# A change to a kernel

A Trainium2 kernel in raw Bass. Each change is traced through the code before it is run; then its result is given, and at the end why.

## The inputs

From the reference program:

~~~python
D_MODEL = 1024
BATCH = 1
SEQ = 512
DEPTH = 1
HEAD_DIM = 64
SWA_HEADS = 8
SWA_KV_HEADS = 2
SWA_WINDOW = 128
DSA_HEADS = 8
DSA_KV_RANK = 128
IDX_HEADS = 8
IDX_DIM = 64
IDX_TOPK_MAX = 256
DSA_QBLOCK = 128
REL_BUCKETS = 32
REL_MAX_DIST = 128
N_SELF_HEADS = SWA_HEADS + DSA_HEADS
MEM_LEN = 256
MEM_HEADS = 4
MEM_HEAD_DIM = D_MODEL // MEM_HEADS
D_FF = 4 * D_MODEL
DN_ALPHA = (2.0 * DEPTH) ** 0.25
DN_BETA = (8.0 * DEPTH) ** -0.25
LN_EPS = 1e-5
NEG_INF = -1e30
IN_SPLITS = (SWA_HEADS * HEAD_DIM,
             SWA_KV_HEADS * HEAD_DIM,
             SWA_KV_HEADS * HEAD_DIM,
             DSA_HEADS * HEAD_DIM,
             DSA_KV_RANK,
             IDX_HEADS * IDX_DIM,
             IDX_DIM,
             IDX_HEADS)
D_IN = sum(IN_SPLITS)
MIX_WIDTH = (SWA_HEADS + DSA_HEADS) * HEAD_DIM
DEPTH_2 = 2
NUM_MIXERS = 4
RMS_EPS = 1e-6
ROPE_THETA = 500000.0
ATTN_BLOCK = 128
SSM_D_INNER = 2 * D_MODEL
SSM_HEAD_DIM = 64
SSM_D_STATE = 128
SSM_N_GROUPS = 8
def setup_inputs(seed=0):
    out = dict(first_inputs(seed))
    for name, value in second_inputs(seed + 1).items():
        if name != "x":
            out[name + "_2"] = value
    return out
def setup_inputs(seed=0):
    import zlib
    import numpy as np
    out = dict(_drawn_inputs(seed))
    spreads = {}
    factors = {'ln_emb_b': 3.269,
     'b_in': 5.532,
     'swa_sinks': 8.0,
     'dsa_kv_norm_g': 7.299,
     'idx_k_ln_g': 5.038,
     'idx_k_ln_b': 8.0,
     'b_o': 4.535,
     'ln1_b': 3.667,
     'xa_bq': 8.0,
     'xa_bkv': 7.695,
     'xa_bo': 4.431,
     'ln2_b': 3.874,
     'b_up': 7.208,
     'b_down': 5.194,
     'ln3_b': 3.869,
     'final_norm_w_2': 2.852,
     'ssm_conv_b_2': 2.93,
     'ssm_D_2': 6.553,
     'ssm_norm_w_2': 3.889,
     'mla_q_norm_w_2': 8.0,
     'mla_kv_norm_w_2': 8.0}
    for name, (base, spread) in spreads.items():
        noise = np.random.default_rng([zlib.crc32(name.encode()), seed]).standard_normal(out[name].shape)
        drawn = base * np.exp(spread * noise) if base else spread * noise
        out[name] = __import__('jax').numpy.asarray(drawn.astype(out[name].dtype))
    for name, factor in factors.items():
        out[name] = (out[name] * factor).astype(out[name].dtype)
    return out
~~~

## The kernel

This version passes the check below. Parts that the changes do not touch are left out, as marked.

~~~python
import concourse.bass as bass
from concourse import mybir
from contextlib import ExitStack
from collections import deque
import numpy as np
F32 = mybir.dt.float32
F32R = mybir.dt.float32r
ACT = mybir.ActivationFunctionType
ALU = mybir.AluOpType
AX = mybir.AxisListType.X
T, D = 512, 1024
ALPHA = 2.0 ** 0.25
EPS1, EPS2 = 1e-5, 1e-6
# ... lines 14 to 100 left out
def column_list():
# ... lines 102 to 113 left out
    return [vec("ln_emb_g", D, same), vec("ln_emb_b", D, same), ("b_in", 16, b_in), vec("b_o", D), vec("ln1_g", D),
# ... lines 115 to 118 left out
            vec("ssm_conv_b_2", 4096), ("ssm_D", 16, per_head), vec("ssm_norm_w_2", 2048),
            vec("mla_q_norm_w_2", 384), vec("mla_kv_norm_w_2", 256), pad32("ssm_dt_bias_2"), pad32("ssm_A_log_2")]
NCOL = sum(n for _, n, _ in column_list())
# ... lines 122 to 124 left out
NROW = sum(n for _, n, _ in row_list())
def constants():
    i = np.arange(128)
    f = np.float32
    ident = np.eye(128, dtype=f)
    tri = (i[:, None] <= i[None, :]).astype(f)
    stri = (i[:, None] > i[None, :]).astype(f)
    causal = np.where(i[None, :] <= i[:, None], 0, NEG).astype(f)
    flip = ident[::-1].copy()
# ... lines 134 to 138 left out
    cst = np.concatenate([ident, tri, stri, causal, flip, cos4, sin4], axis=1)
# ... lines 140 to 149 left out
class Ring:
    def __init__(self, bufs):
        self.free = deque((b, ()) for b in bufs)
    def take(self):
        return self.free.popleft()
    def give(self, buf, *after):
        self.free.append((buf, after))
def program(nc, xT, memT, wall, cols, rows, cst, hot, table, wuk, wuv, out, scr):
    ctx = ExitStack()
    with ctx:
        queues = {"pe": [], "act": [], "dve": [], "pool": [], "sp": []}
        sems = {q: ctx.enter_context(nc.semaphore("s_" + q)) for q in ("pe", "act", "dve", "pool")}
        count = {q: 0 for q in queues}
        passed = {q: {} for q in queues}
        engines = {"pe": nc.tensor, "act": nc.scalar, "dve": nc.vector, "pool": nc.gpsimd, "sp": nc.sync}
        def wait(q, deps):
            for d in deps:
                if isinstance(d, list):
                    wait(q, d)
                elif d is not None and passed[q].get(d[0].name, 0) < d[1]:
                    passed[q][d[0].name] = d[1]
                    queues[q].append(lambda d=d: engines[q].wait_ge(d[0], d[1]))
        def op(q, fn, deps=(), inc=True):
# ... lines 173 to 176 left out
            count[q] += 1
            queues[q].append(lambda: fn().then_inc(sems[q], 1))
            return (sems[q], count[q])
        def act(o, i, func, deps=(), bias=0.0, scale=1.0, accum=None):
            if accum is None:
                return op("act", lambda: nc.scalar.activation(o, i, func, bias=bias, scale=scale), deps)
            return op("act", lambda: nc.scalar.activation(o, i, func, bias=bias, scale=scale, accum_out=accum), deps)
        def tt(o, a, b, f, deps=(), q="dve"):
            return op(q, lambda: engines[q].tensor_tensor(o, a, b, f), deps)
        def ts(o, a, s1, s2, f1, f2=None, deps=(), q="dve"):
            if f2 is None:
                return op(q, lambda: engines[q].tensor_scalar(o, a, s1, None, f1), deps)
            return op(q, lambda: engines[q].tensor_scalar(o, a, s1, s2, f1, f2), deps)
        def stt(o, a, s, b, f1, f2, deps=()):
            return op("dve", lambda: nc.vector.scalar_tensor_tensor(out=o, in0=a, scalar=s, in1=b, op0=f1, op1=f2), deps)
        def copy(o, i, deps=(), q="dve"):
            if q == "act":
                return act(o, i, ACT.Copy, deps)
            return op(q, lambda: engines[q].tensor_copy(o, i), deps)
        def rsqrt(o, i, eps, deps, scale=1.0):
            e = epst[0:o.shape[0], 0 if eps == EPS1 else 1:][:, 0:1]
            t = act(o, i, ACT.Ln, [deps, t_eps], bias=e, scale=scale)
            return act(o, o, ACT.Exp, [t], scale=-0.5)
        def mm(o, l, r, start, stop, deps=(), inc=False):
            return op("pe", lambda: nc.tensor.matmul(o, l, r, start=start, stop=stop, skip_group_check=True), deps, inc)
        def tr(o, i, deps=(), inc=False):
            k = i.shape[0]
            return op("pe", lambda: nc.tensor.transpose(o, i, ident[0:k, 0:k]), deps, inc)
        def dma(o, i, sem, deps=(), q="sp"):
            wait(q, deps)
            queues[q].append(lambda: engines[q].dma_start(o, i).then_inc(sem, 16))
            dcount[sem.name] = dcount.get(sem.name, 0) + 16
            return (sem, dcount[sem.name])
        dcount = {}
        def sem(name):
            return ctx.enter_context(nc.semaphore(name))
        base = 16512
        top = [base]
        def sb(name, shape, dt=F32, at=None):
            n = 4
            for s in shape[1:]:
                n *= s
            off = top[0] if at is None else at
            if at is None:
                top[0] += (n + 31) // 32 * 32
            assert off + n <= 229344, (name, off + n)
            return nc.alloc_sbuf_tensor_at(name, shape, dt, offset=off)
        raw = [sb(f"raw{i}", [128, UNIT]) for i in range(NRAW)]
        whi = [sb(f"whi{i}", [128, UNIT], F32R) for i in range(NSPL)]
        wlo = [sb(f"wlo{i}", [128, UNIT], F32R) for i in range(NSPL)]
        x_at = top[0]
        XH = sb("XH", [128, 8, T], F32R)
        XL = sb("XL", [128, 8, T], F32R)
        b_at = top[0]
        BH = sb("BH", [128, 8, T], F32R)
        BL = sb("BL", [128, 8, T], F32R)
# ... lines 233 to 238 stand in the diff
        on256 = sb("on256", [128, 128])
        on1 = sb("on1", [128, 128])
        b2 = sb("b2", [128, 8, 4])
        epst = sb("epst", [128, 2])
        tmps = [sb(f"tmp{i}", [128, T]) for i in range(4)]
        stat_at = top[0]
        rstd = sb("rstd", [128, T])
        ssum = sb("ssum", [128, T])
        kv_at = top[0]
        KM = sb("KM", [128, 8, 256])
        VM = sb("VM", [128, 2, D])
        phase_base = top[0]
        tmp = Ring([t[:, :] for t in tmps])
        banks = Ring([ctx.enter_context(nc.psum_tensor(f"ps{i}", [128, 512], F32)) for i in range(8)])
        def f32(ap):
            return ap.bitcast(F32)
        colat = {}
        o = 0
        for name, n, _ in column_list():
            colat[name] = o
            o += n
        def col(name, k=0):
            return C[:, colat[name] + k:colat[name] + k + 1]
        rowat = {}
        o = 0
        for name, n, _ in row_list():
# ... lines 265 to 269 left out
        units = [(k, w) for k, w, _ in weight_units()]
        offs = [0]
        for _, w in units:
# ... lines 273 to 277 left out
        at = [0]
# ... lines 279 to 283 left out
        def split_unit(u):
# ... lines 285 to 288 left out
            a = act(h_, r_, ACT.Copy, [landed[u], used_tok.get(u - NSPL)])
            b = tt(l_, r_, f32(h_), ALU.subtract, [landed[u], a, used_tok.get(u - NSPL)], q=split_on[0])
            split_tok[u] = [a, b]
            load_unit(u + NRAW, [a, b])
        def unit(key, ahead=0):
            u = at[0] + ahead
# ... lines 295 to 297 left out
        def unit_done(tok):
            used_tok[at[0]] = tok
            at[0] += 1
            split_unit(at[0] + NSPL - 1)
        def project(key, tiles, K, rhs, rtok, evac, n=T, ends=()):
# ... lines 303 to 305 left out
            for m in range(tiles):
                bank, free = banks.take()
                o_ = bank[:, 0:n]
                c = slice(128 * m, 128 * m + 128)
# ... lines 310 to 319 left out
        def run(*gens):
            for g in gens:
                for _ in g:
                    pass
        def chain(*gens):
            for g in gens:
                yield from g
        def weave(main, side, ratio=1.0):
            due, on = 0.0, True
            for _ in main:
                due += ratio
                while due >= 1 and on:
                    due -= 1
                    on = next(side, "end") != "end"
            run(side)
        def staged(items, whole=True):
            items = list(items)
            live = deque()
            while items or live:
                if items:
                    live.append(items.pop(0))
                for g in list(live):
                    if next(g, "end") == "end":
                        live.remove(g)
                    elif not whole:
                        yield
                if whole:
                    yield
# ... lines 348 to 353 left out
        HOT = sb("HOT", [33, 768 + 16], at=pb)
        RR = sb("RR", [8, 768], at=pb + 3200)
        BIAS = sb("BIAS", [128, 16, 256])
        BFL = sb("BFL", [128, 16, 256], at=pb + 16384)
        MEM = sb("MEM", [128, 8, 256], at=b_at)
        MH = sb("MH", [128, 8, 256], F32R, at=b_at + 8192)
        ML = sb("ML", [128, 8, 256], F32R, at=b_at + 16384)
# ... lines 361 to 370 left out
        t_kt = dma(KT[:, :], cst[:, 0:640], s_k)
        t_rows = dma(RW[:, :], rows, s_k)
        t_kt = t_rows
        t_on = op("pool", lambda: nc.gpsimd.memset(on1k[:, :], 1.0 / 1024))
        t_on = op("pool", lambda: nc.gpsimd.memset(on256[:, :], 1.0 / 256))
        t_on = op("pool", lambda: nc.gpsimd.memset(on1[:, :], 1.0))
        t_eps = op("pool", lambda: nc.gpsimd.memset(epst[:, 0:1], EPS1))
        t_eps = op("pool", lambda: nc.gpsimd.memset(epst[:, 1:2], EPS2))
# ... lines 379 to 382 left out
        for i in range(2):
            ks = slice(4 * i, 4 * i + 4)
            th = act(MH[:, ks, :], MEM[:, ks, :], ACT.Copy, [t_mem[i]])
            tl = tt(ML[:, ks, :], MEM[:, ks, :], f32(MH[:, ks, :]), ALU.subtract, [t_mem[i], th])
# ... lines 387 to 391 left out
        for j, (b, b_next) in enumerate([("ln_emb_b", "b_o"), ("ln1_b", "xa_bo"), ("ln2_b", "b_down")]):
            t_b2 = stt(b2[:, :, j], C[:, colat[b]:colat[b] + 8], ALPHA, C[:, colat[b_next]:colat[b_next] + 8],
                       ALU.mult, ALU.add, [t_c])
# ... lines 395 to 409 left out
        def relative_tiles(tb):
            for i in range(8):
                bank, free = banks.take()
                t = mm(bank[:, :], flip, BFL[:, 2 * i:2 * i + 2, :], True, True, [tb, t_kt, list(free)], inc=True)
# ... lines 414 to 416 left out
        ALL, HALF = slice(0, T), (slice(0, 256), slice(256, T))
        rts = [[None] * 8 for _ in range(2)]
        def halves(hs):
            return (0, 1) if hs is ALL else (HALF.index(hs),)
        def pending():
            xts = [[[] for _ in range(8)] for _ in range(2)]
            return xts, [[xts[0][k], xts[1][k]] for k in range(8)]
        def add_up(k, tok, prev, hs, q):
# ... lines 425 to 427 left out
            return tt(ssum[:, hs], a, R[:, k, hs], ALU.add, [tok, prev, t_on], q=q)
        def layer_norm(hs, total, g, b, alpha, b2j, xfree, xts, keep=False):
# ... lines 430 to 434 left out
            vbank, vfree = banks.take()
            for k in range(8):
                t_d = stt(R[:, k, hs], bank[:, 0:w], -1.0, R[:, k, hs], ALU.mult, ALU.add,
                          [t_m, [rts[h][k] for h in halves(hs)], total])
                buf, bfree = tmp.take()
                t_s = act(buf[:, 0:w], R[:, k, hs], ACT.Square, [t_d, list(bfree)])
                t_v = mm(vbank[:, 0:w], on1k[:, :], buf[:, 0:w], k == 0, k == 7, [t_s, list(vfree)], inc=True)
                tmp.give(buf, t_v)
# ... lines 443 to 445 left out
            t_r = rsqrt(rstd[:, hs], vbank[:, 0:w], EPS1, [t_v])
            banks.give(vbank, t_r)
            yield
            for k in range(8):
                t_n = stt(R[:, k, hs], R[:, k, hs], col(g, k), rstd[:, hs], ALU.mult, ALU.mult, [t_r, t_c, t_v])
                if keep:
                    t_r2 = act(R[:, k, hs], R[:, k, hs], ACT.Identity, [t_n], bias=col(b, k))
                else:
                    t_h = act(XH[:, k, hs], R[:, k, hs], ACT.Identity, [t_n, xfree], bias=col(b, k))
                    t_l = stt(XL[:, k, hs], R[:, k, hs], col(b, k), f32(XH[:, k, hs]), ALU.add, ALU.subtract,
                              [t_n, t_h, xfree])
                    for h in halves(hs):
                        xts[h][k].extend([t_h, t_l])
# ... lines 459 to 463 left out
        def rms_norm(hs, w_, koff, xfree, xts, dest=None):
            w = hs.stop - hs.start
            h, = halves(hs)
            vbank, vfree = banks.take()
            for k in range(8):
                buf, bfree = tmp.take()
                t_s = act(buf[:, 0:w], R[:, k, hs], ACT.Square, [rts[h][k], list(bfree)])
                t_v = mm(vbank[:, 0:w], on1k[:, :], buf[:, 0:w], k == 0, k == 7, [t_s, list(vfree)], inc=True)
                tmp.give(buf, t_v)
                if k % 3 == 2:
                    yield
            t_r = rsqrt(rstd[:, hs], vbank[:, 0:w], EPS2, [t_v])
            banks.give(vbank, t_r)
            yield
            for k in range(8):
                if dest is not None:
                    dest(k, hs, t_r)
                else:
                    buf, bfree = tmp.take()
                    t_n = stt(buf[:, 0:w], R[:, k, hs], col(w_, koff + k), rstd[:, hs], ALU.mult, ALU.mult,
# ... lines 484 to 490 left out
        def residual(total, m0, hs=ALL):
# ... lines 492 to 599 left out
        for _ in range(4):
# ... lines 601 to 605 left out
        top[0] = pb + 16384
        QA = sb("QA", [128, 4, T])
# ... lines 608 to 615 left out
        IQ = sb("IQ", [128, 4, T], at=b_at)
        IKn = sb("IKn", [128, 4, 128], at=b_at + 16384)
        QB = sb("QB", [128, 4, T], at=b_at + 8192)
# ... lines 619 to 647 left out
        e, t2 = into(lambda m: IQ[:, 2 + m, :], 2)
# ... lines 649 to 655 left out
        def by_token():
# ... lines 657 to 667 left out
            buf, bfree = tmp.take()
# ... lines 669 to 706 left out
        def index_scores():
            for n in range(1, 4):
                N = 128 * (n + 1)
                S = SC[n - 1][:, :]
                t_p = None
                for h in range(8):
# ... lines 713 to 716 left out
                    buf, bfree = tmp.take()
# ... lines 718 to 727 left out
        def highest(n):
            S, t_p = SC[n - 1][:, :], score_t[n]
            for r_ in range(16):
                t8 = op("dve", lambda: nc.vector.max(m8[:, :], S), [t_p])
# ... lines 732 to 736 left out
        def rest():
            e, t = into(lambda m: QA[:, m, :], 6)
            yield from project("qa", 2, 8, x_rhs, xt, e)
            e, t1 = into(lambda m: QA[:, 2 + m, :], 8)
# ... lines 741 to 755 left out
            e, t1 = into(lambda m: QB[:, 2 + m, :], 14)
# ... lines 757 to 759 left out
        main, norms, scores = rest(), by_token(), index_scores()
# ... lines 761 to 768 left out
        for _ in range(6):
# ... lines 770 to 778 left out
        def softmax(L, deps, small, sink=None):
            m, nm, sm, es = (small[:, 4 * i:4 * i + 4] for i in range(4))
            t = op("dve", lambda: nc.vector.tensor_reduce(m, L, AX, ALU.max), deps)
            t2 = None
# ... lines 783 to 785 left out
            if sink is not None:
                t2 = tt(es, sink, nm, ALU.add, [t])
                t2 = act(es, es, ACT.Exp, [t2])
            for h in range(4):
                t3 = act(L[:, h, :], L[:, h, :], ACT.Exp, [t], bias=nm[:, h:h + 1], accum=sm[:, h:h + 1])
            return [t2, t3]
        def divide(L, t, small, sink=None):
            sm, es = small[:, 8:12], small[:, 12:16]
# ... lines 794 to 812 left out
        def swa(n, g):
# ... lines 814 to 820 left out
            L = lg[:, :, 0:w]
# ... lines 822 to 836 left out
            if (n, g) == (3, 1):
                swa_done.extend([(sems["pe"], count["pe"]), (sems["dve"], count["dve"])])
# ... lines 839 to 865 left out
        def dsa(n, g):
            N = 128 * (n + 1)
# ... lines 868 to 870 left out
            for b in range(2):
                bank, free = banks.take()
                pr = slice(64 * b, 64 * b + 64)
# ... lines 874 to 877 left out
                t = act(ql[:, b:b + 3:2, :], bank[:, 0:256].rearrange("p (a s) -> p a s", a=2), ACT.Copy,
# ... lines 879 to 885 left out
            L = lg[:, :, 0:N]
# ... lines 887 to 889 left out
            for a in range(4):
# ... lines 891 to 893 left out
                if n == 0:
                    t = tt(L[:, a, :], bank[:, 0:N], BIAS[:, h, 128:256], ALU.add, [tq, rel_ready[15], list(lfree), mv_done if n > 1 else None])
                else:
                    buf, bfree = tmp.take()
                    tb = tt(buf[:, 0:256], BIAS[:, h, :], SC[n - 1][:, near:N], ALU.add,
                            [sel_t[n], rel_ready[15], list(bfree)], q="pool")
                    if near:
                        stt(L[:, a, 0:near], bank[:, 0:near], BIAS[:, h, 0:1], SC[n - 1][:, 0:near], ALU.add, ALU.add,
                            [tq, sel_t[n], list(lfree), mv_done if n > 1 else None])
                    t = tt(L[:, a, near:N], bank[:, near:N], buf[:, 0:256], ALU.add, [tq, tb, list(lfree), mv_done if n > 1 else None])
                    tmp.give(buf, t)
# ... lines 905 to 923 left out
        proj_done = (sems["pe"], count["pe"])
        swa_done, mv_done = [], []
        def both(a, b):
            live = [a, b]
            while live:
                for g in list(live):
                    if next(g, "end") == "end":
                        live.remove(g)
                yield
        def rounds(items):
            def step(i):
                if 0 <= i < len(items):
                    next(items[i], None)
# ... lines 937 to 943 left out
        def values_then():
            yield from memory_values()
            mv_done.append((sems["pe"], count["pe"]))
        blocks = [(n, g) for n in range(4) for g in range(2)]
        attention = rounds([swa(n, g) for n, g in blocks] + [dsa(n, g) for n, g in blocks])
        next(attention)
        next(attention)
        weave(attention, both(values_then(), chain(second, highest(3))), 1.8)
        for i in range(4):
# ... lines 953 to 956 left out
            th = act(BH[:, 4 + i, :], bank[:, :], ACT.Copy, [t])
            tl = tt(BL[:, 4 + i, :], bank[:, :], f32(BH[:, 4 + i, :]), ALU.subtract, [t, th])
            banks.give(bank, tl, th)
            mix_t[4 + i] = [th, tl]
        attn_done = [(sems[q], count[q]) for q in ("pe", "act", "dve", "pool")]
        tot = [None, None]
        for m in range(2):
            run(project("wo", 2, 8, b_rhs, mix_t, residual(tot, 2 * m)))
        xfree = (sems["pe"], count["pe"])
# ... lines 966 to 968 left out
        top[0] = pb
# ... lines 970 to 974 left out
        def evac_q(u_):
            def evac(m, ps, tok):
                t = act(QX[:, 2 * u_ + m, :], ps, ACT.Identity, [tok, attn_done], bias=col("xa_bq", 2 * u_ + m))
# ... lines 978 to 981 left out
        for u_ in range(2, 4):
            run(project("xq", 2, 8, x_rhs, xt, evac_q(u_)))
        bfree_t = (sems["pe"], count["pe"])
# ... lines 985 to 987 left out
        def cross(h):
            P = PX[:, h % 2]
# ... lines 990 to 1001 left out
            t = ts(nm, m, -1.0 / 16, None, ALU.mult, None, [t_m, px_free[h % 2]])
            yield
            for n in range(4):
                t3 = act(P[:, n, :], bks[n // 2][:, 256 * (n % 2):256 * (n % 2) + 256], ACT.Exp, [t, px_free[h % 2]],
                         bias=nm[:, n:n + 1], scale=1.0 / 16, accum=sm[:, n:n + 1])
                if n % 2:
                    banks.give(bks[n // 2], t3)
            t = op("dve", lambda: nc.vector.reciprocal(sm, sm), [t3])
            for n in range(4):
                t = ts(P[:, n, :], P[:, n, :], sm[:, n:n + 1], None, ALU.mult, None, [t])
# ... lines 1012 to 1021 left out
            for d in range(2):
# ... lines 1023 to 1027 left out
                th = act(BH[:, k, :], bank[:, :], ACT.Identity, [tp, bfree_t], bias=col("xa_bkv", 8 + k))
                tl = stt(BL[:, k, :], bank[:, :], col("xa_bkv", 8 + k), f32(BH[:, k, :]), ALU.add, ALU.subtract, [tp, th, bfree_t])
# ... lines 1030 to 1033 left out
        def zipped(gens):
            gens = list(gens)
            live = []
            while gens or live:
                if gens and len(live) < 2:
                    live.append(gens.pop(0))
                for g in list(live):
                    if next(g, "end") == "end":
                        live.remove(g)
                yield
        run(zipped(cross(h) for h in range(4)))
        tot = [None, None]
        for m in range(2):
            run(project("xo", 2, 8, b_rhs, xo_t, residual(tot, 2 * m)))
        cross_done = [(sems[q], count[q]) for q in ("pe", "act", "dve", "pool")]
        xfree = (sems["pe"], count["pe"])
# ... lines 1050 to 1052 left out
        top[0] = kv_at
# ... lines 1054 to 1058 left out
        def evac_up(c, u_):
            Hh, Hl = bufs[c % 2]
            def evac(m, ps, tok):
                k = 2 * u_ + m
                buf, bfree = tmp.take()
                t = act(buf, ps, ACT.Relu, [tok, list(bfree)], bias=col("b_up", 8 * c + k))
                th = act(Hh[:, k, :], buf, ACT.Square, [t, part_free[c % 2]])
                t2 = tt(buf, buf, buf, ALU.mult, [t, th])
                tl = tt(Hl[:, k, :], buf, f32(Hh[:, k, :]), ALU.subtract, [t2, th, part_free[c % 2]])
                tmp.give(buf, tl)
# ... lines 1069 to 1071 left out
        def ff_up(c, u0=0):
            for u_ in range(u0, 4):
                yield from project("up", 2, 8, x_rhs, xt, evac_up(c, u_))
# ... lines 1075 to 1078 left out
        def ff_down(c, n=4):
            ht = list(hid_t[c % 2])
            for u_ in range(n):
                yield from project("down", 2, 8, down_rhs(c), ht, residual(tot if c == 3 else None, 2 * u_))
            part_free[c % 2] = [(sems["pe"], count["pe"])]
        up_first = half_in(("up", "up"), xts, (evac_up(0, 0), evac_up(0, 1)))
        def release():
            yield from xo_rest
            for p_ in part_free:
                p_.extend([cross_done, (sems["pe"], count["pe"])])
        between(release(), norms, up_first)
        run(ff_up(0, 2))
        for c in range(4):
            if c < 3:
                run(ff_up(c + 1))
                run(ff_down(c))
        run(ff_down(3, 2))
        ff_done = [(sems[q], count[q]) for q in ("pe", "act", "dve", "pool")]
        xfree = (sems["pe"], count["pe"])
        xts, xt = pending()
        def ff_rest():
            yield from half_out("down", 2, 2, 8, down_rhs(3), list(hid_t[1]), tot, 4)
            ff_done.append((sems["pe"], count["pe"]))
        norms = [chain(layer_norm(hs, tot, "ln3_g", "ln3_b", 1.0, 0, None, None, keep=True),
                       rms_norm(hs, "norm_w_2", 0, xfree, xts)) for hs in HALF] + [1.6]
        top[0] = kv_at
        DT = sb("DT", [128, 4, 32])
        AA = sb("AA", [128, 4, 32])
        DTE = sb("DTE", [128, 4, 32])
        DEC = sb("DEC", [128, 4, 32])
        negA = sb("negA", [32, 1])
        XS = [sb(f"XS{i}", [128, 2, T]) for i in range(2)]
        BT = [sb(f"BT{i}", [128, T]) for i in range(2)]
        CTs = [sb(f"CTs{i}", [128, T]) for i in range(2)]
        ZS = [sb(f"ZS{i}", [128, 2, T]) for i in range(2)]
        XDT = Ring([sb(f"XDT{i}", [128, 256]) for i in range(2)])
# ... lines 1115 to 1127 stand in the diff
            t = act(x, ps[0:32, :], ACT.Identity, [tok, ff_done], bias=col("ssm_dt_bias_2")[0:32, :])
            t1 = act(u_, ps[0:32, :], ACT.Abs, [tok], bias=col("ssm_dt_bias_2")[0:32, :])
            t2 = act(e_, u_, ACT.Exp, [t1], scale=-1.0)
            t3 = ts(u_, e_, 1.0, None, ALU.add, None, [t2])
            t4 = act(l_, u_, ACT.Ln, [t3])
            t5 = ts(u_, u_, 1.0, None, ALU.subtract, None, [t4])
            t6 = ts(s_, u_, 0.0, None, ALU.is_equal, None, [t5])
            t7 = tt(u_, u_, s_, ALU.add, [t6])
            t8 = op("dve", lambda: nc.vector.reciprocal(q_, u_), [t7])
            t9 = tt(l_, l_, q_, ALU.mult, [t8])
            t10 = tt(l_, l_, s_, ALU.add, [t9])
            t11 = tt(l_, l_, e_, ALU.mult, [t10])
            t12 = stt(e_, x, 0.0, l_, ALU.max, ALU.add, [t11, t])
            t13 = act(negA[:, :], col("ssm_A_log_2")[0:32, :], ACT.Exp, [t_c, ff_done])
            t14 = ts(negA[:, :], negA[:, :], -1.0, None, ALU.mult, None, [t13])
            t15 = ts(x, e_, negA[:, 0:1], None, ALU.mult, None, [t12, t14])
            dtt_t.extend([t12, t15])
            return [t, t1]
        def decays():
            bank, free = banks.take()
            for c in range(4):
                cc = slice(128 * c, 128 * c + 128)
                tr(bank[:, 64 * c:64 * c + 32], DTT[:, 1, cc], [dtt_t, list(free)])
                t = tr(bank[:, 64 * c + 32:64 * c + 64], DTT[:, 0, cc], inc=True)
            v = bank[:, 0:256].rearrange("p (c b h) -> p c b h", c=4, b=2)
            t1 = copy(DT[:, :, :], v[:, :, 0, :], [t])
            t2 = copy(AA[:, :, :], v[:, :, 1, :], [t])
            banks.give(bank, t1, t2)
# ... lines 1156 to 1173 stand in the diff
                t = act(d, ps, ACT.Identity, [tok, after], bias=col("ssm_conv_b_2", ch), scale=col("conv", 96 + ch))
                for s in (1, 2, 3):
                    t = stt(d[:, s:T], ps[:, 0:T - s], col("conv", 32 * (3 - s) + ch), d[:, s:T], ALU.mult, ALU.add, [t, tok])
                return t
            return one
        def group_in(g):
            i = g % 2
            free_ = grp_free.get(g - 2, ff_done)
            xs_t[g], bc_t[g], z_t[g] = [], [], []
            pre = []
            def e1(m, ps, tok):
                t = conv(XS[i][:, m, :], 2 * g + m, free_)(ps, tok)
                pre.append((XS[i][:, m, :], t, xs_t[g]))
                return [t]
            def e2(m, ps, tok):
                t = conv((BT, CTs)[m][i][:, :], 16 + 8 * m + g, free_)(ps, tok)
                pre.append(((BT, CTs)[m][i][:, :], t, bc_t[g]))
                return [t]
            def e3(m, ps, tok):
                t = act(ZS[i][:, m, :], ps, ACT.Copy, [tok, free_])
                pre.append((ZS[i][:, m, :], t, z_t[g]))
                return [t]
            if g:
                yield from project("xs", 2, 8, x_rhs, xt, e1)
                yield from project("bc", 2, 8, x_rhs, xt, e2)
            else:
# ... lines 1200 to 1211 stand in the diff
            hs = slice(4 * g, 4 * g + 4)
            cc = slice(128 * c, 128 * c + 128)
            bank, free = banks.take()
            tr(bank[:, 0:128], xs[:, 0, cc], [xs_t[g], list(free)])
            tr(bank[:, 128:256], xs[:, 1, cc])
            t = tr(bank[:, 256:384], bt[:, cc], [bc_t[g]], inc=True)
            xdt, f1 = XDT.take()
            t_xd = tt(xdt[:, :].rearrange("p (h d) -> p h d", h=4), bank[:, 0:256].rearrange("p (h d) -> p h d", h=4),
                      DT[:, c, hs].unsqueeze(2).to_broadcast([128, 4, 64]), ALU.mult, [t, dec_t, list(f1)])
            t_bk = t_xe = None
            if c < 3:
                btk, f2 = BTK.take()
                t_bk = copy(btk[:, :], bank[:, 256:384], [t, t_xd, list(f2)], q="act")
                xde, f3 = XDE.take()
# ... lines 1226 to 1260 stand in the diff
                scan["y_t"] = []
            state, state_t = scan.get("state", (None, None))
            for h in range(4):
                yb, yf = scan["y"][h // 2]
                o_ = yb[64 * (h % 2):64 * (h % 2) + 64, cc]
                t = mm(o_, xdt[:, 64 * h:64 * h + 64], es[:, h, :], True, c == 0, [t_xd, t_e, list(yf)], inc=c == 0)
# ... lines 1267 to 1275 stand in the diff
                BTK.give(btk, t_s)
                XDE.give(xde, t_s)
                new, f8 = STT_.take()
                if c == 0:
                    n_t = copy(new[:, :], bank[:, 0:256], [t_s, list(f8)])
                else:
                    n_t = tt(new[:, :].rearrange("p (h d) -> p h d", h=4), state[:, :].rearrange("p (h d) -> p h d", h=4),
                             DEC[:, c, hs].unsqueeze(2).to_broadcast([128, 4, 64]), ALU.mult, [state_t, list(f8)])
                    n_t = tt(new[:, :], new[:, :], bank[:, 0:256], ALU.add, [n_t, t_s])
                    STT_.give(state, n_t, t)
                banks.give(bank, n_t)
                scan["state"] = new, n_t
            else:
                STT_.give(state, t)
            XDT.give(xdt, t, t_xe)
            if c < 3:
                return
            yield
            gy, f9 = GY.take()
            vbank, vfree = banks.take()
            for a in range(2):
                t = stt(gy[:, a, :], xs[:, a, :], col("ssm_D", 2 * g + a), scan["y"][a][0][:, :], ALU.mult, ALU.add,
                        [scan["y_t"], xs_t[g], list(f9)])
                banks.give(scan["y"][a][0], t)
                t_g = tt(gy[:, a, :], gy[:, a, :], zs[:, a, :], ALU.mult, [t, z_t[g]])
                buf, bfree = tmp.take()
                t_s = act(buf, gy[:, a, :], ACT.Square, [t_g, list(bfree)])
# ... lines 1303 to 1318 stand in the diff
            for u_ in range(n):
# ... lines 1320 to 1332 stand in the diff
        xts, xt = pending()
        so_rest = half_out("so", 1, 8, 2, lambda k: b_rhs(6 + k), ssd_y[6:8], None, 0)
        norms = [rms_norm(hs, "norm_w_2", 8, xfree, xts) for hs in HALF] + [1.0]
        top[0] = kv_at
        CS = sb("CS", [128, 2, T])
        QCH = sb("QCH", [128, 5, T], F32R)
        QCL = sb("QCL", [128, 5, T], F32R)
        KR = sb("KR", [128, T], at=stat_at + 2048)
        QC = sb("QC", [128, 5, T], at=top[0])
        QN = [sb(f"QN{i}", [128, 2, T]) for i in range(2)]
        QR = [sb(f"QR{i}", [128, T]) for i in range(2)]
        KN = [sb(f"KN{i}", [128, 2, T], at=b_at + 8192 + 4096 * i) for i in range(2)]
        VV = [sb(f"VV{i}", [128, 4, 256], at=b_at + 24576 + 4096 * i) for i in range(2)]
        ZM = sb("ZM", [128, 2, T])
        PM = Ring([sb(f"PM{i}", [128, T])[:, :] for i in range(2)])
        PMT = Ring([sb(f"PMT{i}", [128, 4, 128]) for i in range(2)])
        mm_ = Ring([sb(f"mm{i}", [128, 4]) for i in range(4)])
        s_cs = sem("s_cs")
        t_cs = dma(CS[:, :, :], cst[:, 640:640 + 1024].rearrange("p (a t) -> p a t", a=2), s_cs, ssm_done)
        def rope(dst, ps, tok, after):
            t = tt(dst, ps, CS[:, 0, :], ALU.mult, [tok, t_cs, after])
            buf, bfree = tmp.take()
            for q in range(4):
                s_, d_ = 32 * (q ^ 1), 32 * q
                t2 = tt(buf[d_:d_ + 32, :], ps[s_:s_ + 32, :], CS[s_:s_ + 32, 1, :], ALU.mult, [tok, t_cs, list(bfree)])
            t3 = tt(dst, dst, buf, ALU.add, [t, t2])
            tmp.give(buf, t3)
            return t3, t2
        qc_t = [None] * 5
        kr_t = []
        def evac_c(u_):
            def evac(m, ps, tok):
# ... lines 1365 to 1369 left out
                t3, t2 = rope(KR[:, :], ps, tok, ssm_done)
                kr_t.append(t3)
                return [t3, t2]
            return evac
        c_t = [None] * 5
        def latent_norm(name, k0, k1):
            vbank, vfree = banks.take()
            for k in range(k0, k1):
                buf, bfree = tmp.take()
                t_s = act(buf, QC[:, k, :], ACT.Square, [qc_t[k], list(bfree)])
                t_v = mm(vbank[:, :], on1[:, :], buf, k == k0, k == k1 - 1, [t_s, list(vfree)], inc=True)
                tmp.give(buf, t_v)
            buf, bfree = tmp.take()
            t_r = rsqrt(buf, vbank[:, :], EPS2, [t_v, list(bfree)], 1.0 / (128 * (k1 - k0)))
            banks.give(vbank, t_r)
            for k in range(k0, k1):
                t = stt(QC[:, k, :], QC[:, k, :], col(name, k - k0), buf, ALU.mult, ALU.mult, [t_r, t_v])
                th = act(QCH[:, k, :], QC[:, k, :], ACT.Copy, [t])
                tl = tt(QCL[:, k, :], QC[:, k, :], f32(QCH[:, k, :]), ALU.subtract, [t, th])
                c_t[k] = [th, tl]
            tmp.give(buf, t)
            yield
        between(so_rest, norms, half_in(("cq", "cq"), xts, (evac_c(0), evac_c(1))))
        y_free[0] = [(sems["pe"], count["pe"])]
        weave(project("cq", 2, 8, x_rhs, xt, evac_c(2)), latent_norm("mla_q_norm_w_2", 0, 3), 0.9)
        qn_t, kn_t, v_t, zm_t, qr_t = {}, {}, {}, {}, {}
        pair_free = {}
        def pair_in(p):
            i = p % 2
            free_ = pair_free.get(p - 2, [ssm_done, c_t])
            qn_t[p], kn_t[p], v_t[p] = [], [], []
            def e1(m, ps, tok):
# ... lines 1402 to 1405 left out
                t3, t2 = rope(QR[i][:, :], ps, tok, free_)
                qr_t[p] = t3
                return [t3, t2]
            yield from project("uq", 3, 3, lambda k: (QCH[:, k, :], QCL[:, k, :]), c_t[0:3], e1)
# ... lines 1410 to 1412 left out
            for m in range(2):
                bank, free = banks.take()
                c = slice(128 * m, 128 * m + 128)
# ... lines 1416 to 1423 left out
            for j in range(0, 4, 2):
                bank, free = banks.take()
                for a in range(2):
                    c = slice(128 * (j + a), 128 * (j + a) + 128)
# ... lines 1428 to 1437 left out
        def gate_in(p):
            zm_t[p] = []
            def evac(m, ps, tok):
                t = act(ZM[:, m, :], ps, ACT.Copy, [tok, pair_free.get(p - 1, ssm_done)])
                zm_t[p].append(t)
                return [t]
            yield from project("mz", 2, 8, x_rhs, xt, evac)
# ... lines 1445 to 1449 left out
        def attend(p, a, n):
            i = p % 2
            pr = slice(64 * a, 64 * a + 64)
            N = 128 * (n + 1)
            c = slice(128 * n, 128 * n + 128)
# ... lines 1455 to 1457 left out
            t_m = tt(bank[:, c], bank[:, c], causal, ALU.add, [t])
            sm, sfree = mm_.take()
            t_m = op("dve", lambda: nc.vector.tensor_reduce(sm[:, 0:1], bank[:, 0:N], AX, ALU.max), [t_m, list(sfree)])
            t_m = ts(sm[:, 1:2], sm[:, 0:1], -scale, None, ALU.mult, None, [t_m])
            pm, pfree = PM.take()
            t_e = act(pm[:, 0:N], bank[:, 0:N], ACT.Exp, [t_m, list(pfree)], bias=sm[:, 1:2], scale=scale, accum=sm[:, 2:3])
            banks.give(bank, t_e)
            t_d = op("dve", lambda: nc.vector.reciprocal(sm[:, 3:4], sm[:, 2:3]), [t_e])
            t_p = ts(pm[:, 0:N], pm[:, 0:N], sm[:, 3:4], None, ALU.mult, None, [t_d])
# ... lines 1467 to 1488 left out
            buf, bfree = tmp.take()
            t = tt(buf, obank[:, :], ZM[:, a, :], ALU.mult, [t, zm_t[p], list(bfree)])
            banks.give(obank, t)
            th = act(BH[:, k, :], buf, ACT.Copy, [t, y_free[0]])
            tl = tt(BL[:, k, :], buf, f32(BH[:, k, :]), ALU.subtract, [t, th, y_free[0]])
            tmp.give(buf, th, tl)
            mo_t[k] = [th, tl]
            if a:
                pair_free[p] = [(sems[q], count[q]) for q in ("pe", "act", "dve")]
        def mla_out_proj():
            return out_proj("mo", mo_t, 2, 4, 4)
        def attends(p):
            return staged(attend(p, a, n) for a in range(2) for n in range(4))
        weave(gate_in(0), latent_norm("mla_kv_norm_w_2", 3, 5), 0.9)
        run(pair_in(0))
        for p in range(1, 8):
            first = [gate_in(p - 1)] if p > 1 else []
            if p in (3, 5, 7):
                weave(chain(*first, mla_out_proj(), pair_in(p)), attends(p - 1), 0.6)
            else:
                weave(chain(*first, pair_in(p)), attends(p - 1), 1.1)
        weave(chain(gate_in(7), out_proj("mo", mo_t, 1, 8, 2)), attends(7), 1.0)
        s_out = sem("s_out")
        s_o = []
        def store(k, hs, t_r):
            t = stt(R[:, k, hs], R[:, k, hs], col("final_norm_w_2", k), rstd[:, hs], ALU.mult, ALU.mult, [t_r])
# ... lines 1515 to 1518 left out
        assert at[0] == len(units)
        block = ctx.enter_context(nc.Block())
        @block.sync
        def _(e):
# ... lines 1523 to 1525 left out
        def _(e):
# ... lines 1527 to 1529 left out
        def _(e):
# ... lines 1531 to 1533 left out
        def _(e):
# ... lines 1535 to 1537 left out
        def _(e):
            for f in queues["pool"]:
                f()
def kernel(**inputs):
    import concourse.bacc as _bacc
    from concourse.bass_utils import run_bass_kernel_spmd as _run
# ... lines 1544 to 1546 left out
    arrays = {
        "xT": np.ascontiguousarray(I["x"][0].T),
        "memT": np.ascontiguousarray(I["mem"][0].T),
        "wall": np.concatenate([f(I) for _, _, f in weight_units()], axis=1),
        "cols": np.concatenate([f(I) for _, _, f in column_list()], axis=1),
        "rows": np.ascontiguousarray(np.broadcast_to(np.concatenate([f(I) for _, _, f in row_list()])[None], (128, NROW))),
# ... lines 1553 to 1565 left out
~~~

## The check

Each version is built for the chip and then run in the instruction-level simulator with its race detector on. The run must end, and the outputs must be finite and agree with the reference within bounds. A version can fail by a data race, a semaphore race, a deadlock, NaN or inf, wrong values, a read of memory that it has not written, or a refusal by the build. The simulator fills memory that was never written with NaN and refuses most reads of bytes that still belong to an earlier tile. The race detector takes semaphore waits and drains, with what follows from them, as order. Queue order serves between TensorE's matmuls and transposes, except in the row-tile case below; on another engine it does not order a compute instruction's write after an earlier compute instruction's read, whatever the distance. It also counts as data races, when nothing orders them, two engines on one PSUM bank and 32-partition quadrant, reads included; two matmuls from different row tiles of one tiling mode into one bank and quadrant; and two Pool instructions in which different Q7 cores both read or both write the same 16 partitions, the cores being counted from each operand's start partition. A wait on an engine's compute instruction covers its earlier compute instructions. Most reads of SBUF or PSUM bytes last written under another tensor's name are refused, padding included.

## Change 1, to the kernel above

~~~diff
--- before.py
+++ after.py
@@ -233,6 +233,7 @@
         R = sb("R", [128, 8, T])
         C = sb("C", [128, NCOL])
         RW = sb("RW", [128, NROW])
+        kt_at = top[0]
         KT = sb("KT", [128, 5 * 128])
         ident, tri, stri, causal, flip = (KT[:, 128 * i:128 * i + 128] for i in range(5))
         on1k = sb("on1k", [128, 128])
@@ -1115,13 +1116,15 @@
         XDE = Ring([sb(f"XDE{i}", [128, 256]) for i in range(2)])
         BTK = Ring([sb(f"BTK{i}", [128, 128]) for i in range(2)])
         CBM = Ring([sb(f"CBM{i}", [128, 128]) for i in range(2)])
+        IDR = sb("IDR", [32, 32], F32R)
+        ACH = sb("ACH", [32, T], F32R, at=stat_at)
+        ACL = sb("ACL", [32, T], F32R, at=stat_at + 2048)
+        ACUM = sb("ACUM", [128, 4, 32], at=kt_at + 2048)
         DTT = sb("DTT", [32, 6, T], at=top[0])
-        AH = Ring([sb(f"AH{i}", [128, 4, 128]) for i in range(2)])
-        ES = Ring([sb(f"ES{i}", [128, 4, 128]) for i in range(2)])
-        EC = Ring([sb(f"EC{i}", [128, 4, 128]) for i in range(2)])
+        ESG = sb("ESG", [128, 4, T])
+        ECG = sb("ECG", [128, 4, T - 128])
         STT_ = Ring([sb(f"STT{i}", [128, 256]) for i in range(3)])
         GY = Ring([sb(f"GY{i}", [128, 2, T]) for i in range(1)])
-        RG = sb("RG", [128, T])
         dtt_t = []
         def evac_dt(m, ps, tok):
             x, e_, u_, l_, q_, s_ = (DTT[:, i, :] for i in range(6))
@@ -1156,18 +1159,26 @@
             yield
             bank, free = banks.take()
             mm(bank[:, 0:128], stri, AA[:, :, :], True, True, [t2, list(free)])
-            t = mm(bank[:, 128:256], on1[:, :], AA[:, :, :], True, True, inc=True)
+            mm(bank[:, 128:256], on1[:, :], AA[:, :, :], True, True)
+            t = mm(bank[:, 256:384], tri, AA[:, :, :], True, True, inc=True)
             t3 = act(DTE[:, :, :], bank[:, 0:128].rearrange("p (c h) -> p c h", c=4), ACT.Exp, [t])
             t4 = act(DEC[:, :, :], bank[:, 128:256].rearrange("p (c h) -> p c h", c=4), ACT.Exp, [t])
-            banks.give(bank, t3, t4)
-            dec_t.extend([t1, t2, t3, t4])
+            t5 = act(ACUM[:, :, :], bank[:, 256:384].rearrange("p (c h) -> p c h", c=4), ACT.Copy, [t])
+            banks.give(bank, t5)
+            bank, free = banks.take()
+            for c in range(4):
+                t = mm(bank[0:32, 128 * c:128 * c + 128], AA[:, c, :], tri, True, True, [list(free)], inc=c == 3)
+            t6 = act(ACH[:, :], bank[0:32, :], ACT.Copy, [t, ff_done])
+            t7 = tt(ACL[:, :], bank[0:32, :], f32(ACH[:, :]), ALU.subtract, [t, t6])
+            t8 = act(IDR[:, :], ident[0:32, 0:32], ACT.Copy, [t_kt, ff_done])
+            banks.give(bank, t7)
+            dec_t.extend([t1, t2, t3, t4, t5, t6, t7, t8])
             yield
         dec_t = []
         xs_t, bc_t, z_t = {}, {}, {}
         grp_free = {}
         ssd_y = [None] * 8
         y_free = [ff_done]
-        gprev = {}
         def conv(dst, ch, after):
             def one(ps, tok):
                 d = dst
@@ -1200,12 +1211,28 @@
                 yield from half_in(("xs", "bc"), xts, (e1, e2))
                 yield from project("dt", 1, 8, x_rhs, xt, evac_dt)
             yield from project("z", 2, 8, x_rhs, xt, e3)
-            if g == 0:
-                yield from decays()
             for d, t, toks in pre:
                 toks.append(act(d, d, ACT.Silu, [t]))
             exp_table()
         scan = {}
+        def scan_decays(g):
+            before = [(sems["pe"], count["pe"]), dec_t]
+            scan["es"], scan["ec"] = [], []
+            for h in range(4):
+                hd = 4 * g + h
+                one = IDR[:, hd:hd + 1].to_broadcast([32, 128])
+                bank, free = banks.take()
+                mm(bank[:, :], one, ACH[:, :], True, False, [dec_t, list(free)])
+                t = mm(bank[:, :], one, ACL[:, :], False, True, inc=True)
+                for c in range(4):
+                    cc = slice(128 * c, 128 * c + 128)
+                    t1 = ts(ESG[:, h, cc], bank[:, cc], ACUM[:, c, hd:hd + 1], 0.0, ALU.subtract, ALU.min, [t, before])
+                t2 = act(ECG[:, h, :], bank[:, 128:T], ACT.Exp, [t1, before])
+                banks.give(bank, t2)
+                scan["ec"].append(t2)
+                scan["es"].append(act(ESG[:, h, :], ESG[:, h, :], ACT.Exp, [t1]))
+                if h % 2:
+                    yield
         def group_scan(g, c):
             i = g % 2
             xs, bt, ct, zs = XS[i], BT[i], CTs[i], ZS[i]
@@ -1226,35 +1253,19 @@
                 t_xe = tt(xde[:, :].rearrange("p (h d) -> p h d", h=4), xdt[:, :].rearrange("p (h d) -> p h d", h=4),
                           DTE[:, c, hs].unsqueeze(2).to_broadcast([128, 4, 64]), ALU.mult, [t_xd, list(f3)], q="pool")
             banks.give(bank, t_xd, t_bk)
-            ah, f4 = AH.take()
-            t_ah = tt(ah[:, :, :], stri.unsqueeze(1).to_broadcast([128, 4, 128]),
-                      AA[:, c, hs].unsqueeze(2).to_broadcast([128, 4, 128]), ALU.mult, [dec_t, t_kt, list(f4)], q="pool")
             bank, free = banks.take()
             t = mm(bank[:, 0:128], bt[:, cc], ct[:, cc], True, True, [bc_t[g], list(free)], inc=True)
             cbm, f5 = CBM.take()
             t_cb = tt(cbm[:, :], bank[:, 0:128], tri, ALU.mult, [t, list(f5)])
             banks.give(bank, t_cb)
             yield
+            es = ESG[:, :, cc]
+            t_e = tt(es, es, cbm[:, :].unsqueeze(1).to_broadcast([128, 4, 128]), ALU.mult, [scan["es"], t_cb])
+            CBM.give(cbm, t_e)
             ec, t_ec = None, None
             if c:
-                bank, free = banks.take()
-                for h in range(4):
-                    t = mm(bank[:, 128 * h:128 * h + 128], AA[:, c, 4 * g + h:4 * g + h + 1].to_broadcast([128, 128]), tri,
-                           True, True, [dec_t, list(free)], inc=h == 3)
-                ec, f7 = EC.take()
-                t_ec = act(ec[:, :, :], bank[:, :].rearrange("p (h t) -> p h t", h=4), ACT.Exp, [t, list(f7)])
-                banks.give(bank, t_ec)
-                t_ec = tt(ec[:, :, :], ec[:, :, :], ct[:, cc].unsqueeze(1).to_broadcast([128, 4, 128]), ALU.mult,
-                          [t_ec, bc_t[g]], q="pool")
-            bank, free = banks.take()
-            for h in range(4):
-                t = mm(bank[:, 128 * h:128 * h + 128], ah[:, h, :], tri, True, True, [t_ah, list(free)], inc=h == 3)
-            AH.give(ah, t)
-            es, f6 = ES.take()
-            t_e = act(es[:, :, :], bank[:, :].rearrange("p (h t) -> p h t", h=4), ACT.Exp, [t, list(f6)])
-            banks.give(bank, t_e)
-            t_e = tt(es[:, :, :], es[:, :, :], cbm[:, :].unsqueeze(1).to_broadcast([128, 4, 128]), ALU.mult, [t_e, t_cb])
-            CBM.give(cbm, t_e)
+                ec = ECG[:, :, 128 * c - 128:128 * c]
+                t_ec = tt(ec, ec, ct[:, cc].unsqueeze(1).to_broadcast([128, 4, 128]), ALU.mult, [scan["ec"], bc_t[g]], q="pool")
             yield
             if c == 0:
                 scan["y"] = [banks.take() for _ in range(2)]
@@ -1267,9 +1278,6 @@
                 if c:
                     t = mm(o_, state[:, 64 * h:64 * h + 64], ec[:, h, :], False, True, [state_t, t_ec], inc=True)
             scan["y_t"].append(t)
-            ES.give(es, t)
-            if c:
-                EC.give(ec, t)
             if c < 3:
                 bank, free = banks.take()
                 t_s = mm(bank[:, 0:256], btk[:, :], xde[:, :], True, True, [t_bk, t_xe, list(free)], inc=True)
@@ -1303,16 +1311,17 @@
                 t_v = mm(vbank[:, :], on256[:, :], buf, a == 0, a == 1, [t_s, list(vfree)], inc=True)
                 tmp.give(buf, t_v)
             grp_free[g] = [(sems[q], count[q]) for q in ("pe", "act", "dve", "pool")]
-            t_r = rsqrt(RG[:, :], vbank[:, :], EPS2, [t_v, gprev.get(0)])
+            rg, bfree = tmp.take()
+            t_r = rsqrt(rg, vbank[:, :], EPS2, [t_v, list(bfree)])
             banks.give(vbank, t_r)
             yield
             for a in range(2):
                 k = (2 * g + a) % 8
-                t = stt(gy[:, a, :], gy[:, a, :], col("ssm_norm_w_2", 2 * g + a), RG[:, :], ALU.mult, ALU.mult, [t_r])
+                t = stt(gy[:, a, :], gy[:, a, :], col("ssm_norm_w_2", 2 * g + a), rg, ALU.mult, ALU.mult, [t_r])
                 th = act(BH[:, k, :], gy[:, a, :], ACT.Copy, [t, y_free[0]])
                 tl = tt(BL[:, k, :], gy[:, a, :], f32(BH[:, k, :]), ALU.subtract, [t, th, y_free[0]])
                 ssd_y[k] = [th, tl]
-            gprev[0] = t
+            tmp.give(rg, t)
             GY.give(gy, th, tl)
         def out_proj(key, ys, n, tiles, K, k0=0):
             yt = [ys[k0 + k] for k in range(K)]
@@ -1320,13 +1329,18 @@
                 yield from project(key, tiles, K, lambda k: b_rhs(k0 + k), yt, residual(None, tiles * u_))
             y_free[0] = [(sems["pe"], count["pe"])]
         def scans(g):
-            return staged((group_scan(g, c) for c in range(4)), whole=False)
+            return chain(scan_decays(g), staged((group_scan(g, c) for c in range(4)), whole=False))
         between(ff_rest(), norms, group_in(0))
         for g in range(1, 8):
             if g == 5:
                 weave(chain(out_proj("so", ssd_y, 4, 2, 8), group_in(g)), scans(g - 1), 0.6)
             else:
-                weave(group_in(g), scans(g - 1), 1.2)
+                main = group_in(g)
+                if g == 1:
+                    for _ in range(4):
+                        next(main)
+                    run(decays())
+                weave(main, scans(g - 1), 1.3)
         weave(out_proj("so", ssd_y, 4, 2, 6), scans(7), 1.2)
         ssm_done = [(sems[q], count[q]) for q in ("pe", "act", "dve", "pool")]
         xfree = (sems["pe"], count["pe"])
~~~

### Trace

1. Hunks in order.
 - `kt_at` records the start of KT.
 - The state-space phase gains `IDR`, `ACH` on the bytes of `rstd`, `ACL` on the bytes of `ssum`, `ACUM` at `kt_at + 2048`, and `ESG`, `ECG`. It loses AH, ES, EC and RG, and DTT still starts at `top[0]`.
 - `decays` gains one matmul in its second bank, a third bank, and tokens t5 to t8. `gprev` goes.
 - `decays` leaves `group_in`.
 - `scan_decays` is new.
 - `group_scan` multiplies slices of ESG and ECG in place, with the gives of the removed rings gone.
 - RG becomes a `tmp` slot.
 - `scans` chains the two, g == 1 runs `decays` after four steps of main, and the ratio becomes 1.3.

2. Space. Removed: three rings of 2 × 2048 = 12288 bytes, plus RG 2048, so 14336. Added: ESG 8192, ECG 4 × 384 × 4 = 6144, IDR 128, so 14464. Growth is 128 bytes per partition. The full total cannot be formed because UNIT and NRAW are left out; the sum is skipped.

3. ACUM. KT is 2560 bytes, and `flip` is its fifth block, bytes 2048 to 2560. ACUM takes 4 × 32 × 4 = 512 bytes, exactly `flip`. The printed reader of `flip` is `relative_tiles`, long before, on PE. t5 waits on `t`, a later PE instruction, so those reads are complete. `ident`, `tri`, `stri` and `causal` lie below byte 2048 and keep their owner. Uses of `flip` in left-out lines are not visible.

4. ACH over `rstd`. Could a norm still read `rstd`? The norms are emitted within `between(ff_rest(), norms, group_in(0))`, before g == 1. Their last readers are `stt` on DVE. In `decays` the copy t2 is a later DVE instruction, PE waits on t2, and t6 waits on PE's `t`; this covers every earlier DVE read. The next use of `rstd` is `rms_norm(hs, "norm_w_2", 8, ...)`, whose `rsqrt` waits on t_v, a PE instruction after the last ACH matmul of `scan_decays(7)`. It writes `rstd[:, hs]` on all partitions before reading it, so the name check is satisfied.

5. ACL over `ssum`. t7 on DVE waits on PE's `t` and on t6. Between here and KR the calls are `residual(None, ...)`; its body is left out, but the None total is the form used for passes that make no sum. KR's writes wait on `ssm_done`, which holds PE's count after all scans.

6. `decays` by numbers. The second bank holds three 128-column results, each a single start/stop matmul. Later starts clear bits only, as the Trainium skill's PSUM page states, so the data stays. `tri` stationary gives the inclusive sum over i ≤ t, so ACUM[t, c, h] is the running sum. t3, t4 and t5 are all on ACT, so giving the bank with t5 covers all three. In the third bank, `AA[:, c, :]` is [128, 32] stationary and the output is [32, 128] on partitions 0 to 31, for c = 0 to 3, giving the transposed running sum. ACT reads it at t6 and DVE at t7 after t6, so the two never meet in the bank; t7 frees it.

7. IDR takes bytes of an earlier phase. t8 carries `t_kt` and `ff_done`; `ff_done` receives PE's last count from `ff_rest` before this wait is emitted. All three F32R operands are written by instructions with F32R outputs, as XH and XL are.

8. Move of `decays`. `dtt_t` is filled by `evac_dt` in `group_in(0)`, which ends before the loop. Could the four `next(main)` exhaust the generator? `group_in(1)` projects xs, bc and z, two tiles each; the yields inside `project` are left out, but no printed line suggests fewer than one a tile. DTT stays live meanwhile: nothing printed writes ESG or ECG before `scan_decays(0)`. PE's wait on `dtt_t` needs only ACT and DVE work queued earlier, so no cycle arises. A `project` bank left open is a different ring slot.

9. `scan_decays` for g = 0, h = 0. The stationary operand is column 0 of IDR broadcast to [32, 128], K = 32. The product is row 0 of ACH on all 128 partitions, and the second matmul adds ACL. Both use the same row tile, bank and queue, with start then stop. A zero-step stationary operand was already used in fp32 for AA; whether F32R adds a rule about it, the Trainium skill does not say. The moving operand is [32, 512], and one bank holds 512 fp32.

10. Order in that bank. Four DVE `ts` wait on `t`; t2 on ACT waits on t1, the last of them; the bank is given with t2. DVE and ACT do not overlap in it. The `ts` has one PSUM tensor input, a [128, 1] pointer scalar and an immediate, a legal form.

11. Reuse of ESG and ECG. `before` holds PE's count at the first step of `scan_decays(g)`, and `weave` ends the previous scans with `run(side)`. The last readers are the y matmuls of c = 3, and h = 3 increments. PE itself waited on t_e (DVE) and t_ec (Pool), so PE's count covers the in-place multiplies. For g = 0 the same count covers the transposes reading DTT, which lies under ESG and 4096 bytes of ECG. For h = 2 and 3 nothing reads in between, because `chain` finishes `scan_decays` first.

12. In-place products. t_e waits on `scan["es"]`, four ACT tokens, and on t_cb. For c = 0 ECG is unused; c = 1 takes columns 0 to 128, c = 3 takes 256 to 384, matching `bank[:, 128:T]`. t_ec on Pool touches SBUF only and waits on `scan["ec"]`. The removed `ES.give` and `EC.give` are replaced by `before`.

13. Values. The old exponent was the sum over s < i ≤ t, which is acum_t − acum_s for t ≥ s. The new one is the same, capped at 0. For t < s the cap keeps exp at 1, and `cbm` is zero there through `tri`. The old ec exponent was the sum over i ≤ t, the same row. The hi and lo pair keeps nearly fp32 precision, so the subtraction loses little.

14. RG to `tmp`. `rg` is held over one yield, and the four-slot ring has other printed users that give within their step. `tmp.give(rg, t)` names the second `stt`, the last DVE reader; a later writer waits for it. `rsqrt` receives `list(bfree)`.

15. Weaving. At g == 5, `scans(4)` writes BH[0], BH[1] while `out_proj` reads them, and `y_free[0]` is set only when `out_proj` is emitted. The side now starts with two more yields and the ratio 0.6 is unchanged, so those writes are emitted later than before. The ratio 1.3 applies only where no `out_proj` runs. `grp_free` is set after all group reads of XS, BT and CTs.

16. Weighing. No fault was found. The riskiest new access is the overwrite of ESG and ECG in each group, closed by `before = [(sems["pe"], count["pe"]), dec_t]`; next come ACH over `rstd`, closed by t6's wait on PE, and the F32R broadcast operand. The forecast is a pass, with remaining doubt on a build rule for that operand and on left-out lines.

Verdict before the run: it passes the check (chance of passing: 80 in 100).

### Result

The version passed the check.

## Why change 1 passed

A near version produced NaN or inf:

~~~text
NonfiniteError: dt.float32@ESG_148_set:[[2048, 128], [1, 512]]_acted has 4770 nonfinite elements, 7.2784423828125%
~~~

From that version to this one:

~~~diff
--- before.py
+++ after.py
@@ -1225,6 +1225,7 @@
                 mm(bank[:, :], one, ACH[:, :], True, False, [dec_t, list(free)])
                 t = mm(bank[:, :], one, ACL[:, :], False, True, inc=True)
-                t1 = tt(ESG[:, h, :].rearrange("p (c t) -> p c t", c=4), bank[:, :].rearrange("p (c t) -> p c t", c=4),
-                        ACUM[:, :, hd].unsqueeze(2).to_broadcast([128, 4, 128]), ALU.subtract, [t, before])
+                for c in range(4):
+                    cc = slice(128 * c, 128 * c + 128)
+                    t1 = ts(ESG[:, h, cc], bank[:, cc], ACUM[:, c, hd:hd + 1], 0.0, ALU.subtract, ALU.min, [t, before])
                 t2 = act(ECG[:, h, :], bank[:, 128:T], ACT.Exp, [t1, before])
                 banks.give(bank, t2)
@@ -1260,5 +1261,5 @@
             yield
             es = ESG[:, :, cc]
-            t_e = stt(es, es, 1.0, cbm[:, :].unsqueeze(1).to_broadcast([128, 4, 128]), ALU.min, ALU.mult, [scan["es"], t_cb])
+            t_e = tt(es, es, cbm[:, :].unsqueeze(1).to_broadcast([128, 4, 128]), ALU.mult, [scan["es"], t_cb])
             CBM.give(cbm, t_e)
             ec, t_ec = None, None
~~~

The place most likely to break is the exponent. By its construction the old code could not make it positive: `ah` was `stri` times `AA`, so for a query position t before the source position s the sum was empty and the exponent was 0. The new code forms the running sum at t minus the running sum at s for every pair. `AA` is negative, because `negA` is multiplied by -1.0 and then by the softplus result, so the running sum falls with position. For t < s the difference is therefore positive and can be large.

The line that keeps it right is `t1 = ts(..., 0.0, ALU.subtract, ALU.min, ...)`. It caps the exponent at 0 before `ACT.Exp`, so the unwanted half becomes 1. The product with `cbm`, which `tri` zeroes there, removes it. For t >= s the cap changes nothing beyond rounding.

The near version subtracted without a cap and applied `ALU.min` with 1.0 only after the exponential, in `t_e`. The message names an ESG write of 128 by 512, 65536 elements, with 4770 nonfinite; that fits the `Exp` over `ESG[:, h, :]`. By the check's rule, from the message, an inf on the way is enough to fail. Whether the later `min` would have given finite outputs was not run.

On a chip. No chip run of this version is shown, and a pass in the simulator leaves that open.

The trace in hindsight. Step 13 decided it: "The new one is the same, capped at 0" and "the cap keeps exp at 1". It did not say that the uncapped difference is positive and overflows, nor that the old `stri` mask had prevented this, and step 16 ranked other accesses as riskiest. The pass settles, for the builder and simulator, the doubt in step 9 about the F32R broadcast operand. Steps 3, 5 and 8 rested partly on left-out lines: further uses of `flip`, the body of `residual`, and the yields of `project`.

To carry over. When a masked sum inside an exponential is replaced by a difference of running sums, work out the sign of the difference on the masked half and check that it is bounded before the exponential, since a clamp or a zero mask afterwards comes too late for a check on intermediate values.
